# A change to a kernel

A Trainium2 kernel in raw Bass. Each change is traced through the code before it is run; then its result is given, and at the end why.

## The inputs

From the reference program:

~~~python
D_MODEL = 1024
BATCH = 1
SEQ = 512
DEPTH = 1
EPS = 1e-6
MLA_HEADS = 8
MLA_Q_LORA = 256
MLA_KV_LORA = 256
MLA_NOPE = 64
MLA_ROPE = 32
MLA_V = 64
MLA_QK = MLA_NOPE + MLA_ROPE
MLA_W = MLA_HEADS * MLA_V
ROPE_THETA = 10000.0
Q_BLOCK = 128
DN_HEADS = 8
DN_DK = 64
DN_DV = 64
DN_KW = DN_HEADS * DN_DK
DN_VW = DN_HEADS * DN_DV
DN_CONV = 5
DN_CHUNK = 64
MEM_TOKENS = 256
MEM_HEADS = 4
MEM_HD = 128
MEM_W = MEM_HEADS * MEM_HD
N_BRANCH = 3
D_FF = -(-8 * D_MODEL // (3 * 256)) * 256
IN_SIZES = (MLA_Q_LORA, MLA_KV_LORA, MLA_ROPE,
            DN_KW, DN_KW, DN_VW, DN_VW,
            2 * DN_HEADS, 2 * DN_HEADS,
            MEM_W,
            N_BRANCH * D_MODEL)
IN_COLS = sum(IN_SIZES)
kernel_name = "hybrid_mla_gdn_mem_encoder"
_drawn_inputs = setup_inputs
def setup_inputs(seed: int = 0) -> dict:
    key = jax.random.key(seed)
    ks = iter(jax.random.split(key, 40))
    f32 = jnp.float32
    nrm = lambda shape, fan_in: jax.random.normal(next(ks), shape, f32) * (fan_in ** -0.5)
    gain = lambda shape: 1.0 + 0.02 * jax.random.normal(next(ks), shape, f32)
    L = DEPTH
    x = jax.random.normal(next(ks), (BATCH, SEQ, D_MODEL), f32)
    mem = jax.random.normal(next(ks), (BATCH, MEM_TOKENS, D_MODEL), f32)
    positions = (jnp.arange(SEQ, dtype=jnp.int32)[None, :]
                 + jax.random.randint(next(ks), (BATCH, 1), 0, 4096, dtype=jnp.int32))
    a_log = jnp.log(jax.random.uniform(next(ks), (L, 2, DN_HEADS), f32, 1.0, 16.0))
    dt = jnp.exp(jax.random.uniform(next(ks), (L, 2, DN_HEADS), f32,
                                    float(np.log(1e-3)), float(np.log(1e-1))))
    dt_bias = dt + jnp.log(-jnp.expm1(-dt))
    return {
        "x": x,
        "mem": mem,
        "positions": positions,
        "norm_mix": gain((L, D_MODEL)),
        "w_in": nrm((L, D_MODEL, IN_COLS), D_MODEL),
        "mla_q_norm": gain((L, MLA_Q_LORA)),
        "mla_w_uq": nrm((L, MLA_Q_LORA, MLA_HEADS * MLA_QK), MLA_Q_LORA),
        "mla_kv_norm": gain((L, MLA_KV_LORA)),
        "mla_w_ukv": nrm((L, MLA_KV_LORA, MLA_HEADS * (MLA_NOPE + MLA_V)), MLA_KV_LORA),
        "dn_conv": nrm((L, DN_CONV, 2 * DN_KW + DN_VW), DN_CONV),
        "dn_a_log": a_log,
        "dn_dt_bias": dt_bias,
        "dn_out_norm": gain((L, DN_DV)),
        "mem_norm": gain((L, D_MODEL)),
        "mem_w_kv": nrm((L, D_MODEL, 2 * MEM_W), D_MODEL),
        "w_branch_mla": nrm((L, MLA_W, D_MODEL), MLA_W),
        "w_branch_dn": nrm((L, DN_VW, D_MODEL), DN_VW),
        "w_branch_mem": nrm((L, MEM_W, D_MODEL), MEM_W),
        "w_out": nrm((L, D_MODEL, D_MODEL), D_MODEL),
        "norm_ffn": gain((L, D_MODEL)),
        "ffn_w_gate_up": nrm((L, D_MODEL, 2 * D_FF), D_MODEL),
        "ffn_w_down": nrm((L, D_FF, D_MODEL), D_FF),
        "final_norm": gain((D_MODEL,)),
    }
def setup_inputs(seed=0):
    import zlib
    import numpy as np
    out = dict(_drawn_inputs(seed))
    spreads = {}
    factors = {'norm_mix': 4.131,
     'mla_q_norm': 21.451,
     'mla_kv_norm': 23.465,
     'dn_out_norm': 24.93,
     'mem_norm': 29.369,
     'norm_ffn': 13.97,
     'final_norm': 22.575}
    for name, (base, spread) in spreads.items():
        noise = np.random.default_rng([zlib.crc32(name.encode()), seed]).standard_normal(out[name].shape)
        drawn = base * np.exp(spread * noise) if base else spread * noise
        out[name] = __import__('jax').numpy.asarray(drawn.astype(out[name].dtype))
    for name, factor in factors.items():
        out[name] = (out[name] * factor).astype(out[name].dtype)
    return out
~~~

## The kernel

This version passes the check below. Parts that the changes do not touch are left out, as marked.

~~~python
from contextlib import ExitStack
import concourse.bass as bass
from concourse import mybir
import numpy as np
F32 = mybir.dt.float32
F32R = mybir.dt.float32r
BF16 = mybir.dt.bfloat16
I32 = mybir.dt.int32
ALU = mybir.AluOpType
ACT = mybir.ActivationFunctionType
AX = mybir.AxisListType
P = 128
SEQ, D = 512, 1024
NT, KD = SEQ // P, D // P
MEM = 256
NM = MEM // P
EPS = 1e-6
H, NOPE, ROPE, DV = 8, 64, 32, 64
QK = NOPE + ROPE
LORA = 256
MH, MHD = 4, 128
DK = 64
TAPS = 5
CT = 12
# ... lines 25 to 42 left out
V_MIX, V_MEM, V_FFN, V_Q, V_KV, V_CONV = 0, 8, 16, 24, 26, 28
NV = V_CONV + TAPS * CT
# ... lines 45 to 62 left out
def weight_blocks(w_in, w_uq, w_ukv, w_mem, w_br, w_out, w_gu, w_dn):
    def rows(w, c0, n, k0=0, k=KD):
# ... lines 65 to 77 left out
    for i in range(2):
        out.append((("z", i), [rows(w_in, C_Z + 256 * i, 256)], KD, 256))
    for c in range(4):
        for b in range(3):
            out.append((("gate", c, b), [rows(w_in, C_GATE + b * D + 256 * c, 256)], KD, 256))
        for b in range(3):
            out.append((("br", c, b), [rows(w_br[b], 256 * c, 256, k=4)], 4, 256))
    for half in range(2):
        for kk in range(2):
            out.append((("wo", half, kk), [rows(w_out, 512 * half, 512, 4 * kk, 4)], 4, 512))
    for f in range(NF):
        out.append((("gu", f), [rows(w_gu, f * P, P), rows(w_gu, D_FF + f * P, P)], KD, 256))
    for half in range(2):
# ... lines 91 to 94 left out
def psum_uses():
    uses, count, ring = {}, [0] * 8, {}
    def use(key, bank):
        uses[key] = (bank, count[bank])
        count[bank] += 1
    def turn(key, banks):
        n = ring.get(banks, 0)
        ring[banks] = n + 1
        use(key, banks[n % len(banks)])
    low, high, every = (0, 1, 2, 3), (4, 5, 6, 7), tuple(range(8))
# ... lines 105 to 110 stand in the diff
        for t in range(NT):
            turn(("c", cb, t), low)
    for k in range(4):
        turn(("cT", k), high)
    for h in range(MH):
        turn(("mq", h), low)
    for k in range(KD):
# ... lines 118 to 132 left out
    attention("mem", MH, (0, 1, 2))
    for t in range(NT):
        turn(("mem", "oT", t), (3,))
    def heads(which, t):
# ... lines 137 to 227 left out
    for half in range(2):
# ... lines 229 to 235 left out
    for half in range(2):
# ... lines 237 to 239 left out
def hybrid_encoder_kernel(nc, tables, x, mem, positions, norm_mix, w_in, mla_q_norm, mla_w_uq, mla_kv_norm,
# ... lines 241 to 251 left out
    RAW = 3
    ctx = ExitStack()
    with ctx:
# ... lines 255 to 264 left out
        KB = 1024
        ident = put("ident", [P, P])
# ... lines 267 to 279 left out
        vcol = put("vcol", [P, NV])
# ... lines 281 to 289 left out
        small = put("small", [P, 4, 64])
        rstd = put("rstd", [P, 64])
# ... lines 292 to 301 left out
        w_raw = [at(f"w_raw{i}", [P, 2048], F32, ring + 8 * KB * i) for i in range(RAW)]
        w_hi = [at(f"w_hi{i}", [P, 2048], F32R, ring + 8 * KB * (RAW + i)) for i in range(2)]
        w_lo = [at(f"w_lo{i}", [P, 2048], F32R, ring + 8 * KB * (RAW + 2 + i)) for i in range(2)]
# ... lines 305 to 309 left out
        def v(name, shape, kb, dt=F32):
            return at(name, shape, dt, v0 + int(kb * KB))
# ... lines 312 to 315 left out
        x_tok = v("x_tok", [P, NT, D], 56)
        square = v("square", [P, D], 92)
        table_in = v("table_in", [P, MASKS, P], 80)
        vrow = v("vrow", [NV, P], 90)
# ... lines 320 to 360 left out
        Zs = in_ring("Zs", [P, 2, 4, P], 44)
        rhs_rows = in_ring("rhs_rows", [P, 2, 2, 4, P], 48, F32R)
        kb_tok = in_ring("kb_tok", [P, 2, 512], 40)
        block_p = [in_ring("block_p0", [P, 1024], 44), v("block_p1", [P, 1024], 20)]
# ... lines 365 to 370 stand in the diff
        part = v("part", [P, 2, SEQ], 44)
        extra = v("extra", [P, 2, SEQ], 48)
        mT_hi = v("mT_hi", [P, KD, SEQ], 0, F32R)
        mT_lo = v("mT_lo", [P, KD, SEQ], 16, F32R)
        x1 = v("x1", [P, NT, D], 90)
        xs1 = v("xs1", [P, NT, D], 56)
        square3 = v("square3", [P, D], 72)
        act_hi = v("act_hi", [P, NF, SEQ], 0, F32R)
        act_lo = v("act_lo", [P, NF, SEQ], 2 * NF, F32R)
        fin_w = at("fin_w", [P, D], F32, hbase)
        y_out = at("y_out", [P, NT, D], F32, hbase + 4 * KB)
        square4 = at("square4", [P, D], F32, hbase + 20 * KB)
        psum = ctx.enter_context(nc.psum_tensor("psum", [P, 8, 512], F32))
        def sem(name):
            return ctx.enter_context(nc.semaphore(name))
        bank_full = [sem(f"bank_full{i}") for i in range(8)]
        bank_free = [sem(f"bank_free{i}") for i in range(8)]
        w_landed = [sem(f"w_landed{i}") for i in range(RAW)]
        w_hi_done, w_lo_done, w_part_used = sem("w_hi_done"), sem("w_lo_done"), sem("w_part_used")
        act_done, dve_done, pool_done = sem("act_done"), sem("dve_done"), sem("pool_done")
# ... lines 391 to 396 stand in the diff
        out_stored = sem("out_stored")
        consts_ready = sem("consts_ready")
        warm_ready = sem("warm_ready")
        rope_in = sem("rope_in")
        rope_ready = sem("rope_ready")
        ssq_ready = sem("ssq_ready")
        ms_ready = sem("ms_ready")
        root_ready = sem("root_ready")
        xs_ready = sem("xs_ready")
# ... lines 406 to 460 left out
        def bank(key, parts=P, cols=512):
            return psum[0:parts, uses[key][0], 0:cols]
        def claim(pe, key):
            b, n = uses[key]
            if n > 0:
                pe.wait_ge(bank_free[b], n)
        def filled(eng, key):
            b, n = uses[key]
            eng.wait_ge(bank_full[b], n + 1)
        def released(eng, key):
            b, n = uses[key]
            eng.wait_ge(bank_free[b], n + 1)
        def full(key):
            return bank_full[uses[key][0]]
        def free(key):
            return bank_free[uses[key][0]]
        def consumed(eng, n):
            kind, *i = blocks[n][0]
            last = {"dn": lambda: ("dn", 2 * i[0] + 1), "c": lambda: ("c", i[0], NT - 1), "mq": lambda: ("mq", 2 * i[0] + 1),
# ... lines 480 to 488 left out
        def wview(tiles, n):
            k, width = blocks[n][2], blocks[n][3]
            return tiles[n % len(tiles)][:, 0:k * width].rearrange("p (k n) -> p k n", k=k)
        def hi(name):
            return wview(w_hi, index[name])
        def lo(name):
            return wview(w_lo, index[name])
# ... lines 496 to 499 left out
        def f32(ap):
            return ap.bitcast(F32)
        tile_of = lambda g, d: g if d == 0 else NT - 1 - g
        def col(t, d):
# ... lines 504 to 518 stand in the diff
                for g in range(NT):
                    sp.wait_ge(lt_ready, 2 * g + 2)
                    square_of = LT[g][:, :, :, :].rearrange("p u j n -> p (u j) n")
                    for k in range(P // BLOCK):
                        b = slice(BLOCK * k, BLOCK * k + BLOCK)
                        sp.dma_start(block_n[g, :, k].rearrange("h r c -> r h c"), square_of[b, :, b]).then_inc(blocks_out[g], 16)
# ... lines 525 to 529 left out
            def blocks_back(q):
                for g in (2 * q, 2 * q + 1):
                    sp.wait_ge(blocks_out[g], 16 * (P // BLOCK))
                if q > 0:
                    sp.wait_ge(inverse_out[q - 1], 16)
                sp.dma_start(block_in[:, :], block_n[2 * q:2 * q + 2].rearrange("g h k r c -> (g h k) (r c)")).then_inc(blocks_in[q], 16)
            def blocks_inverse(q):
                sp.wait_ge(inverse_ready, q + 1)
                sp.dma_start(block_x[2 * q:2 * q + 2].rearrange("g h k r c -> (g h k) (r c)"), block_in[:, :]).then_inc(inverse_out[q], 16)
                sp.wait_ge(inverse_out[q], 16)
                filled(sp, ("G", NT - 1, 1, 1))
                for g in (2 * q, 2 * q + 1):
                    sp.dma_start(Zcomp[:, g, :, :], block_x[g].rearrange("h k r c -> (k r) h c")).then_inc(inverse_in[g], 16)
            for n, (name, sources, k, width) in enumerate(blocks):
                if n == FIRST_AFTER_DN:
                    move_blocks()
                    filled(sp, ("P1", NT - 2, LEVELS - 1, 1))
                    sp.wait_ge(z0_ready, 2 * NT)
                    sp.wait_ge(zm_ready, 2 * SPAN * (NT - 1) + 2)
                if n == FIRST_AFTER_DN + 1:
                    filled(sp, ("P1", NT - 1, LEVELS - 1, 1))
# ... lines 551 to 560 stand in the diff
                    at_col += c
            ot = out[0].rearrange("(t p) d -> t p d", p=P)
            for t in range(NT):
                sp.wait_ge(y_ready, t + 1)
                sp.dma_start(ot[t], y_out[:, t, :]).then_inc(out_stored, 16)
            sp.wait_ge(out_stored, 16 * NT)
        @block.gpsimd
# ... lines 568 to 573 stand in the diff
            pool.dma_start(freq[:, :], tables[:, NC:NC + ROPE // 2]).then_inc(consts_landed, 16)
            pool.dma_start(rowsel[:, :], tables[:, NC + ROPE // 2:NC + ROPE // 2 + 10]).then_inc(consts_landed, 16)
            pool.dma_start(pos_i[:, :], positions[0].rearrange("(t p) -> p t", p=P)).then_inc(consts_landed, 16)
            pool.dma_start(alog[:, :], dn_a_log[0].rearrange("a b -> (a b)").partition_broadcast(P)).then_inc(consts_landed, 16)
# ... lines 578 to 581 left out
            pool.dma_start(mem_tok[:, :, :], mem[0].rearrange("(t p) d -> p t d", p=P)).then_inc(mem_landed, 16)
            link_n = [0]
            def link(ins):
                link_n[0] += 1
                ins.then_inc(pool_done, 1)
                pool.wait_ge(pool_done, link_n[0])
            def rotate(xh, n, cb, sb, scratch, done, count):
# ... lines 589 to 591 left out
                for dst, half, table in ((t[0], lo_, cb), (t[1], hi_, sb), (t[2], lo_, sb)):
                    link_n[0] += 1
                    pool.tensor_tensor(dst, half, table, ALU.mult).then_inc(pool_done, 1)
                link(pool.tensor_tensor(t[3], hi_, cb, ALU.mult))
# ... lines 596 to 601 stand in the diff
            released(pool, ("mem", "oT", NT - 1))
            for t in range(NT):
                released(pool, ("uqA", t))
                released(pool, ("uqB", t))
# ... lines 606 to 610 left out
            for t in range(NT):
                kv_ = k_tok[:, t, :].rearrange("p (h n) -> p h n", n=DK)
                pool.tensor_tensor(kv_, kv_, heads(rstd[:, 32 + t * 8:32 + t * 8 + 8]), ALU.mult).then_inc(tok_ready, 1)
# ... lines 614 to 628 left out
            def join(g, p):
# ... lines 630 to 632 left out
                pool.tensor_tensor(lt, lt, dec_lo[:, p, :, :], ALU.add).then_inc(lt_ready, 1)
# ... lines 634 to 725 left out
        def _(pe):
            def need(name):
                pe.wait_ge(w_lo_done, index[name] + 1)
# ... lines 729 to 732 left out
            def by_feature(key, wname, c0, a_hi, a_lo, n=SEQ, k_n=KD, source=None):
                claim(pe, key)
                o = bank(key, P, n)
                wh, wl = hi(wname), lo(wname)
# ... lines 737 to 742 stand in the diff
            def by_token(key, wname, c0, c1, a_hi, a_lo, t, k_n=KD, k0=0):
                claim(pe, key)
                o = bank(key, P, c1 - c0)
                wh, wl = hi(wname), lo(wname)
                for k in range(k_n):
# ... lines 748 to 769 stand in the diff
                    by_token(("c", cb, t), ("c", cb), 0, 256, hT_hi, hT_lo, t)
            for i in range(2):
                need(("mq", i))
                for j in range(2):
                    by_feature(("mq", 2 * i + j), ("mq", i), j * P, hT_hi, hT_lo)
            pe.wait_ge(xs_ready, 2 * NT)
            for k in range(4):
                claim(pe, ("cT", k))
                for t in range(NT):
                    m = pe.transpose(bank(("cT", k))[:, t * P:(t + 1) * P], c_tok[:, t, k * P:(k + 1) * P], ident[:, :])
                m.then_inc(full(("cT", k)), 1)
            pe.wait_ge(xs_ready, 2 * NT + NM)
            for k in range(KD):
                claim(pe, ("memT", k))
                for t in range(NM):
                    m = pe.transpose(bank(("memT", k))[:, t * P:(t + 1) * P], mem_tok[:, t, k * P:(k + 1) * P], ident[:, :])
                m.then_inc(full(("memT", k)), 1)
# ... lines 787 to 789 left out
            claim(pe, key)
# ... lines 791 to 794 left out
            m.then_inc(full(key), 1)
            key = ("gtot",)
            claim(pe, key)
            pe.matmul(bank(key, P, 64), ones[:, :], dg[:, 2, :], start=True, stop=True).then_inc(full(key), 1)
# ... lines 799 to 808 left out
            def attention(name, nh, nk, q_of, k_of, v_of, width, beside=lambda n: None):
                total = NT * nh
                cols = nk * P
                def scores(n):
# ... lines 813 to 815 left out
                    pe.matmul(bank(key, P, cols), q_of(h)[:, t * P:(t + 1) * P], k_of(h), start=True,
                              stop=True).then_inc(full(key), 1)
                def turn(n):
# ... lines 819 to 823 left out
                    m.then_inc(full(key), 1)
                def values(n):
# ... lines 826 to 833 left out
                    m.then_inc(full(key) if h == nh - 1 else pv_done, 1)
                def rows(t):
# ... lines 836 to 840 left out
                    m.then_inc(full(key), 1)
# ... lines 842 to 865 left out
            def head_T(which, t, ready):
                pe.wait_ge(ready, t + 1)
                for g in range(2):
# ... lines 869 to 874 left out
                    m.then_inc(full(key), 1)
            def to_tokens(t, pt):
# ... lines 877 to 880 left out
                m.then_inc(full(key), 1)
            def turn_keys(k):
# ... lines 883 to 887 left out
                m.then_inc(full(key), 1)
# ... lines 889 to 908 left out
            def turn_rows():
# ... lines 910 to 914 left out
                m.then_inc(full(key), 1)
            def scaled_keys(g):
                for d in range(2):
# ... lines 918 to 922 left out
                    m.then_inc(full(key), 1)
            def decay(kind, g, p):
                pe.wait_ge(rows_ready, 3)
                for d, key in ((0, ("Df", kind, g, p)), (1, ("Db", kind, g, p))):
                    claim(pe, key)
                    q = slice(32 * tile_of(g, d), 32 * tile_of(g, d) + 32)
                    pe.matmul(bank(key), lhs_rows[q, d, :], rhs_rows[q, d, p, :, :].rearrange("p j n -> p (j n)"), start=True,
                              stop=True).then_inc(full(key), 1)
            def pairs(kind, g, d):
# ... lines 932 to 936 left out
                for j in range(4):
                    for p in range(2):
# ... lines 939 to 943 left out
                        if j == 3:
                            m.then_inc(full(key), 1)
# ... lines 946 to 965 left out
            def first_inverse(g):
                for p in range(2):
# ... lines 968 to 972 left out
                    m.then_inc(full(key), 1)
            def level_first(g, s):
                for p in range(2):
# ... lines 976 to 984 left out
                    m.then_inc(full(key), 1)
# ... lines 986 to 993 left out
            def level_second(g, s):
                for p in range(2):
# ... lines 996 to 1001 left out
                    m.then_inc(zc_step if s < LEVELS - 1 else full(key), 1)
            def level_turn(g, s):
                for p in range(2):
# ... lines 1005 to 1009 left out
                    m.then_inc(full(key), 1)
            def scan_keys(g):
                for d in range(2):
# ... lines 1013 to 1019 left out
                    m.then_inc(full(key), 1)
            def scan_queries(g):
                for d in range(2):
# ... lines 1023 to 1028 left out
                    m.then_inc(full(key), 1)
            def scan_values(g):
                for d in range(2):
# ... lines 1032 to 1041 left out
                    m.then_inc(full(key), 1)
            def scan_outputs(g):
                for d in range(2):
# ... lines 1045 to 1052 left out
                    m.then_inc(full(key), 1)
            def scan_update(g):
                for d in range(2):
# ... lines 1056 to 1062 left out
                    m.then_inc(full(key), 1)
# ... lines 1064 to 1112 left out
            for k in range(4):
# ... lines 1114 to 1117 left out
                m.then_inc(full(key), 1)
# ... lines 1119 to 1128 left out
            for half in range(2):
                for kk in range(2):
# ... lines 1131 to 1134 left out
                    for t in range(NT):
# ... lines 1136 to 1142 left out
                        if kk == 1:
                            m.then_inc(full(key), 1)
                    if kk == 0:
                        m.then_inc(w_part_used, 1)
            def turn_x1(k, t):
# ... lines 1148 to 1150 left out
                if t == NT - 1:
                    m.then_inc(full(("h2T", k)), 1)
            for t in range(NT):
                pe.wait_ge(xs_ready, 2 * NT + NM + t + 1)
# ... lines 1155 to 1163 left out
            for half in range(2):
                for f0 in range(0, NF, 4):
# ... lines 1166 to 1170 left out
                    for t in range(NT):
# ... lines 1172 to 1177 left out
                        if f0 + 4 >= NF:
                            m.then_inc(full(key), 1)
# ... lines 1180 to 1182 left out
        def _(act):
            link_n = [0]
            def link(ins):
                link_n[0] += 1
                ins.then_inc(act_done, 1)
                act.wait_ge(act_done, link_n[0])
            def A(o, i, f=ACT.Copy, **kw):
                return nc.scalar.activation(o, i, f, **kw)
            def prep(name):
                if name is None:
                    return
                n = index[name]
                act.wait_ge(w_landed[n % RAW], 32 * (n // RAW + 1))
                if n >= 2:
                    consumed(act, n - 2)
                size = blocks[n][2] * blocks[n][3]
                A(w_hi[n % 2][:, 0:size], w_raw[n % RAW][:, 0:size]).then_inc(w_hi_done, 1)
# ... lines 1200 to 1203 left out
            def squares(src, scratch, dst):
                if ssq_n[0]:
                    act.wait_ge(ssq_ready, ssq_n[0])
                ssq_n[0] += 1
                A(scratch, src, ACT.Square, accum_out=dst).then_inc(ssq_ready, 1)
            def root(which, out_, in_, t=0):
                act.wait_ge(ms_ready, ROOTS_BEFORE[which] + t + 1)
                A(out_, in_, ACT.Sqrt).then_inc(root_ready, 1)
            warm_n = [0]
            def root_tables():
                warm_n[0] += 1
                A(warm[:, warm_n[0]:warm_n[0] + 1], warm[:, 0:1], ACT.Sqrt)
# ... lines 1216 to 1235 stand in the diff
            A(cos[:, :, :].rearrange("p t w -> p (t w)"), rope_t[:, 1, :], ACT.Sin).then_inc(rope_ready, 1)
            for i in range(6):
                if i > 0:
                    prep(after(("dn", i)))
                for j in range(2):
                    ct = 2 * i + j
                    filled(act, ("dn", ct))
                    c = V_CONV + 2 * CT + ct
                    A(dnT[:, ct, :], bank(("dn", ct)), scale=vcol[:, c:c + 1]).then_inc(conv_first, 1)
                    if ct > 0:
                        released(act, ("dn", ct - 1))
                        A(dnT[:, ct - 1, :], dnT[:, ct - 1, :], ACT.Silu).then_inc(dnT_ready, 1)
            for cb in range(3):
                prep(after(("c", cb)))
                for t in range(NT):
                    key = ("c", cb, t)
                    filled(act, key)
                    if cb < 2:
# ... lines 1254 to 1257 left out
                        ins = A(square[:, 256 * (n % 4):256 * (n % 4) + 256], bank(key, P, 256), ACT.Square,
                                accum_out=small[:, 0, cb * NT + t:cb * NT + t + 1])
# ... lines 1260 to 1277 left out
            A(dg[:, 3, :], dg[:, 1, :], ACT.Exp, scale=-1.0).then_inc(dg_e, 1)
# ... lines 1279 to 1290 left out
            for i in range(4):
                prep(after(("mkv", i)))
                for j in range(2):
                    if i < 2:
                        key, dst, sc = ("mk", 2 * i + j), mkT[:, 2 * i + j, :], MHD ** -0.5
                    else:
                        key, dst, sc = ("mv", i - 2, j), mv_tok[:, j, 256 * (i - 2):256 * (i - 2) + 256], 1.0
# ... lines 1298 to 1300 left out
            def attention(name, nh, nk, base_n, dst, beside=lambda n: None):
                cols = nk * P
# ... lines 1303 to 1383 left out
            def gap(kind, g, p):
# ... lines 1385 to 1388 left out
                A(dec[:, p, :, :], bank(key).rearrange("p (h n) -> p h n", h=4), ACT.Relu, scale=-1.0).then_inc(free(key), 1)
# ... lines 1390 to 1521 left out
            for half in range(2):
                for f0 in range(0, NF, 4):
                    prep(after(("down", half, f0)))
            root_tables()
            for t in range(NT):
                act.wait_ge(x2_ready, NT + t + 1)
                squares(x1[:, t, :], square4[:, :], small[:, 0, t:t + 1])
                root("final", small[:, 2, t:t + 1], small[:, 1, t:t + 1], t)
        @block.vector
        def _(dve):
            link_n = [0]
            def link(ins):
                link_n[0] += 1
                ins.then_inc(dve_done, 1)
                dve.wait_ge(dve_done, link_n[0])
            def tt(o, a, b, op):
                return dve.tensor_tensor(o, a, b, op)
            def prep(name):
                if name is None:
                    return
                n = index[name]
                size = blocks[n][2] * blocks[n][3]
                dve.wait_ge(w_hi_done, n + 1)
                tt(w_lo[n % 2][:, 0:size], w_raw[n % RAW][:, 0:size], f32(w_hi[n % 2][:, 0:size]),
                   ALU.subtract).then_inc(w_lo_done, 1)
# ... lines 1547 to 1575 stand in the diff
            link(dve.tensor_copy(pos_f[:, :], pos_i[:, :]))
            w = ROPE // 2
            ang, turns, half_turn = rope_t[:, 0, :], rope_t[:, 1, :], rope_t[:, 2, :]
            link(tt(ang.rearrange("p (t w) -> p t w", w=w), pos_f[:, :].unsqueeze(2).broadcast_to([P, NT, w]),
                    freq[:, :].unsqueeze(1).broadcast_to([P, NT, w]), ALU.mult))
            for far in (FAR, 1.0):
                link(dve.tensor_scalar(turns, ang, 1.0 / (TWO_PI * far), MAGIC, ALU.mult, ALU.add))
                link(dve.tensor_scalar(turns, turns, -MAGIC, None, ALU.add))
                for piece in (PI_A, PI_B, PI_C):
                    link(dve.scalar_tensor_tensor(out=ang, in0=turns, scalar=-piece * far, in1=ang,
                                                  op0=ALU.mult, op1=ALU.add))
            link(dve.tensor_scalar(turns, ang, np.pi / 2, None, ALU.add))
            link(dve.tensor_scalar(half_turn, turns, float(np.pi), -TWO_PI, ALU.is_gt, ALU.mult))
            link(tt(turns, turns, half_turn, ALU.add))
            link(dve.tensor_scalar(turns, turns, 3.1415925, -3.1415925, ALU.min, ALU.max))
            dve.tensor_scalar(ang, ang, 3.1415925, -3.1415925, ALU.min, ALU.max).then_inc(rope_in, 1)
            for i in range(6):
                if i > 0:
                    prep(after(("dn", i)))
                for j in range(2):
                    ct = 2 * i + j
                    key = ("dn", ct)
                    dve.wait_ge(conv_first, ct + 1)
                    for tap in (0, 1, 3, 4):
                        s = tap - TAPS // 2
                        a, b = max(0, -s), SEQ - max(0, s)
                        c = V_CONV + tap * CT + ct
# ... lines 1603 to 1619 left out
            for t in range(NT):
                dve.tensor_scalar(c_tok[:, t, 0:256], c_tok[:, t, 0:256], rstd[:, t:t + 1], None, ALU.mult)
                dve.tensor_scalar(c_tok[:, t, 256:512], c_tok[:, t, 256:512], rstd[:, NT + t:NT + t + 1], None,
                                  ALU.mult).then_inc(xs_ready, 1)
            dve.wait_ge(ssq_ready, NT + NM)
            rsqrt("mem", slice(32, 32 + NM), D, rstd[:, 32:32 + NM])
            for t in range(NM):
                dve.tensor_scalar(mem_tok[:, t, :], mem_tok[:, t, :], rstd[:, 32 + t:33 + t], None,
                                  ALU.mult).then_inc(xs_ready, 1)
# ... lines 1629 to 1642 left out
            def attention(name, nh, nk, pv_before, beside=lambda n: None):
                cols = nk * P
                width = 512 // nh
# ... lines 1646 to 1649 left out
                    dve.tensor_reduce(smax[:, n % 4:n % 4 + 1], bank((name, "S", n), P, cols), AX.X, ALU.max,
                                      negate=True).then_inc(max_ready, 1)
# ... lines 1652 to 1692 left out
            tt(dg[:, 5, :], dg[:, 1, :], dg[:, 0, :], ALU.subtract).then_inc(gc_ready, 1)
            attention("mem", MH, NM, 0)
            prep(("ukv", 0))
            for t in range(NT):
                for pt in range(2):
                    n = 2 * t + pt
                    released(dve, ("tok", t, pt))
                    dve.tensor_reduce(small[:, 0, pt * 32 + t * 8:pt * 32 + t * 8 + 8],
                                      square2[:, n % 2, :].rearrange("p (h n) -> p h n", n=DK), AX.X,
                                      ALU.add).then_inc(sq_ready, 1)
            dve.wait_ge(sq_ready, 2 * NT)
            rsqrt("qk", slice(0, 64), 1.0, rstd[:, :])
            dve.tensor_scalar(rstd[:, 0:32], rstd[:, 0:32], DK ** -0.5, None, ALU.mult).then_inc(rstd_dn, 1)
# ... lines 1706 to 1719 left out
            for t in range(NT):
# ... lines 1721 to 1724 left out
                dst = qk_tok[:, t % 2, :].rearrange("p (h n) -> p h n", n=QK)
# ... lines 1726 to 1731 left out
                dve.tensor_copy(dst[:, :, NOPE:QK], kr).then_inc(k_placed, 1)
            def quad(key):
                return bank(key).rearrange("p (h n) -> p h n", h=4)
            def rows_split():
# ... lines 1736 to 1739 left out
                dve.tensor_scalar(lhs_rows[:, :, :], two, rowsel[:, 0:1], rowsel[:, 1:2], ALU.mult, ALU.add).then_inc(rows_ready, 1)
# ... lines 1741 to 1747 left out
            def gap(kind, g, p):
# ... lines 1749 to 1751 left out
                dve.scalar_tensor_tensor(out=dec[:, p, :, :], in0=quad(key), scalar=0.0, in1=dec[:, p, :, :], op0=ALU.min,
                                         op1=ALU.subtract).then_inc(free(key), 1)
# ... lines 1754 to 1808 left out
            def block_joined(q):
                link(dve.memset(diag[:, BLOCK:2 * BLOCK, 0:1], 0.0))
                square_of = lambda a: a.rearrange("p (i k) -> p i k", i=BLOCK)
                tt(square_of(block_in[:, :]), square_of(block_fb[:, 0, 0:256]),
                   square_of(block_fb[:, 1, 0:256]).rearrange("p i k -> p k i"), ALU.add).then_inc(inverse_ready, 1)
# ... lines 1814 to 1883 left out
            def scan_keys(g):
                for d in range(2):
# ... lines 1886 to 1890 left out
                    tt(r_tok[:, d, :], r_tok[:, d, :], scaled[d][:, :], ALU.add).then_inc(free(key), 1)
# ... lines 1892 to 1912 left out
            def scan_outputs(g):
                for d in range(2):
# ... lines 1915 to 1918 left out
                    tt(o_tok[:, t, :], bank(key), o_tok[:, t, :], ALU.add).then_inc(free(key), 1)
            def scan_update(g):
                for d in range(2):
# ... lines 1922 to 1925 left out
                    for p in range(2):
                        h = slice(64 * p, 64 * p + 64)
                        src, dst = quad(key)[h, :, h], state[h, d, :, h]
# ... lines 1929 to 1985 left out
            for t in range(NT):
                dve.wait_ge(o_squared, t + 1)
                dve.tensor_reduce(small[:, 0, t * 8:t * 8 + 8], square2[:, t % 2, :].rearrange("p (h n) -> p h n", n=DV),
                                  AX.X, ALU.add).then_inc(sq_ready, 1)
# ... lines 1990 to 1995 left out
            for t in range(NT):
                ov = o_tok[:, t, :].rearrange("p (h n) -> p h n", n=DV)
                tt(ov, ov, heads(rstd[:, 32 + t * 8:32 + t * 8 + 8]), ALU.mult).then_inc(o_norm, 1)
            prep(("gate", 0, 1))
            for b, src in ((0, oT_mla), (2, oT_mem)):
                dve.wait_ge(osplit_hi, 1 + b // 2)
                tt(oT_lo[:, b, :, :], src[:, :, :], f32(oT_hi[:, b, :, :]), ALU.subtract).then_inc(osplit_lo, 1)
# ... lines 2003 to 2012 left out
            tt(oT_lo[:, 1, :, :], oT_dn[:, :, :], f32(oT_hi[:, 1, :, :]), ALU.subtract).then_inc(osplit_lo, 1)
            for c in range(4):
# ... lines 2015 to 2039 left out
                for j in range(2):
                    dve.wait_ge(merge_hi, 2 * c + j + 1)
                    tt(mT_lo[:, 2 * c + j, :], part[:, j, :], f32(mT_hi[:, 2 * c + j, :]), ALU.subtract).then_inc(merge_lo, 1)
# ... lines 2043 to 2055 left out
            for t in range(NT):
                if t + 1 < NT:
                    residual(1, t + 1)
                dve.wait_ge(ssq_ready, NT + NM + t + 1)
                rsqrt("ffn", slice(t, t + 1), D, rstd[:, t:t + 1], t)
                dve.tensor_scalar(xs1[:, t, :], x1[:, t, :], rstd[:, t:t + 1], None, ALU.mult).then_inc(xs_ready, 1)
# ... lines 2062 to 2072 left out
            def add_glu(half, t):
# ... lines 2074 to 2076 left out
                tt(xv, xv, bank(key), ALU.add).then_inc(x2_ready, 1)
# ... lines 2078 to 2083 left out
            for t in range(NT):
                if t + 1 < NT:
                    add_glu(1, t + 1)
                dve.wait_ge(ssq_ready, 2 * NT + NM + t + 1)
# ... lines 2088 to 2108 left out
~~~

## The check

Each version is built for the chip and then run in the instruction-level simulator with its race detector on. The run must end, and the outputs must be finite and agree with the reference within bounds. A version can fail by a data race, a semaphore race, a deadlock, NaN or inf, wrong values, a read of memory that it has not written, or a refusal by the build. The simulator fills memory that was never written with NaN and refuses most reads of bytes that still belong to an earlier tile.

## Change 1, to the kernel above

~~~diff
--- before.py
+++ after.py
@@ -105,6 +105,7 @@
     turn(("vec",), high)
     for k in range(KD):
         turn(("hT", k), every)
+    use(("vec2",), 5)
     for ct in range(CT):
         turn(("dn", ct), low)
     for cb in range(3):
@@ -365,6 +366,7 @@
         block_n = nc.dram_tensor("block_n", (NT, H, P // BLOCK, BLOCK, BLOCK), F32, kind="Internal").ap()
         block_x = nc.dram_tensor("block_x", (NT, H, P // BLOCK, BLOCK, BLOCK), F32, kind="Internal").ap()
         oT_dn = v("oT_dn", [P, 4, SEQ], 0)
+        idle = v("idle", [P, SEQ], 0, F32R)
         oT_hi = v("oT_hi", [P, 3, 4, SEQ], 56, F32R)
         oT_lo = v("oT_lo", [P, 3, 4, SEQ], 80, F32R)
         sig = v("sig", [P, 6, SEQ], 32)
@@ -391,6 +393,13 @@
         x_landed = [sem(f"x_landed{t}") for t in range(NT)]
         consts_landed = sem("consts_landed")
         vec_landed = sem("vec_landed")
+        vec2_landed = sem("vec2_landed")
+        first_landed = sem("first_landed")
+        first_hi = sem("first_hi")
+        first_lo = sem("first_lo")
+        idle_ready = sem("idle_ready")
+        xs_right = sem("xs_right")
+        x_rstd = sem("x_rstd")
         mem_landed = sem("mem_landed")
         x1_landed = sem("x1_landed")
         fin_landed = sem("fin_landed")
@@ -504,15 +513,11 @@
             return t * 16 + d * 8
         VEC_ROWS = [(norm_mix[0], V_MIX, 8), (mem_norm[0], V_MEM, 8), (norm_ffn[0], V_FFN, 8),
                     (mla_q_norm[0], V_Q, 2), (mla_kv_norm[0], V_KV, 2)]
-        ROOTS_BEFORE = {"x": 0, "c": NT, "mem": NT + 1, "qk": NT + 2, "o": NT + 3, "ffn": NT + 4, "final": 2 * NT + 4}
+        ROOTS_BEFORE = {"x": 0, "c": 2, "mem": 3, "qk": 4, "o": 5, "ffn": 6, "final": NT + 6}
         block = ctx.enter_context(nc.Block())
         @block.sync
         def _(sp):
             xt = x[0].rearrange("(t p) d -> t p d", p=P)
-            sp.dma_start(ident[:, :], tables[:, 0:P]).then_inc(vec_landed, 16)
-            for a, r, n in VEC_ROWS:
-                sp.dma_start(vrow[r:r + n, :], a.rearrange("(r p) -> r p", p=P)).then_inc(vec_landed, 16)
-            sp.dma_start(vrow[V_CONV:NV, :], dn_conv[0].rearrange("j (r p) -> (j r) p", p=P)).then_inc(vec_landed, 16)
             for t in range(NT):
                 sp.dma_start(x_tok[:, t, :], xt[t]).then_inc(x_landed[t], 16)
             def move_blocks():
@@ -551,10 +556,16 @@
                     sp.wait_ge(tri_ready, 8 * NT)
                 if n == FIRST_AFTER_DN + 2:
                     filled(sp, ("Zc", NT - 1, 1))
+                if n == RAW:
+                    sp.wait_ge(first_lo, 1)
                 if n >= RAW:
                     sp.wait_ge(w_lo_done, n - RAW + 1)
                 at_col = 0
                 dst = w_raw[n % RAW][:, 0:k * width].rearrange("p (k n) -> p k n", k=k)
+                if n == 0:
+                    sp.dma_start(dst[:, 0:k // 2, :], sources[0][:, 0:k // 2, :]).then_inc(first_landed, 16)
+                    sp.dma_start(dst[:, k // 2:k, :], sources[0][:, k // 2:k, :]).then_inc(w_landed[0], 32)
+                    continue
                 for s in sources:
                     c = s.shape[2]
                     sp.dma_start(dst[:, :, at_col:at_col + c], s).then_inc(w_landed[n % RAW], 32 // len(sources))
@@ -568,6 +579,10 @@
         def _(pool):
             NC = 4 * P + MASKS * P
             pool.memset(warm[:, 0:1], 1.0).then_inc(warm_ready, 1)
+            for a, r, n in VEC_ROWS[1:]:
+                pool.dma_start(vrow[r:r + n, :], a.rearrange("(r p) -> r p", p=P)).then_inc(vec2_landed, 16)
+            pool.dma_start(vrow[V_CONV:NV, :], dn_conv[0].rearrange("j (r p) -> (j r) p", p=P)).then_inc(vec2_landed, 16)
+            pool.wait_ge(w_landed[0], 32)
             pool.dma_start(table_in[:, :, :], tables[:, 4 * P:NC].rearrange("p (a b) -> p a b", b=P)).then_inc(consts_landed, 16)
             pool.dma_start(upto[:, :, :], tables[:, P:3 * P].rearrange("p (a b) -> p a b", b=P)).then_inc(consts_landed, 16)
             pool.dma_start(ones[:, :], tables[:, 3 * P:4 * P]).then_inc(consts_landed, 16)
@@ -596,6 +611,9 @@
                 link(pool.tensor_tensor(lo_, t[0], t[1], ALU.subtract))
                 pool.tensor_tensor(hi_, t[2], t[3], ALU.add).then_inc(done, 1)
                 pool.wait_ge(done, count)
+            half = slice(KD // 2 * 256, KD * 256)
+            pool.wait_ge(w_hi_done, 1)
+            pool.tensor_tensor(w_lo[0][:, half], w_raw[0][:, half], f32(w_hi[0][:, half]), ALU.subtract).then_inc(w_lo_done, 1)
             pool.wait_ge(rope_ready, 2)
             released(pool, ("c", 2, NT - 1))
             rotate(krab[:, :, 0:ROPE], NT, cos[:, :, :], sin[:, :, :], rope_k, kr_roped, 1)
@@ -737,6 +755,8 @@
                 for k in range(k_n):
                     if source:
                         released(pe, (source, k))
+                    if wname == ("dn", 0) and c0 == 0 and k == k_n // 2:
+                        need(wname)
                     m = product(o, wh[:, k, c0:c0 + P], wl[:, k, c0:c0 + P], a_hi[:, k, 0:n], a_lo[:, k, 0:n],
                                 k == 0, k == k_n - 1)
                 m.then_inc(full(key), 1)
@@ -748,22 +768,37 @@
                     m = product(o, a_hi[:, k0 + k, t * P:(t + 1) * P], a_lo[:, k0 + k, t * P:(t + 1) * P],
                                 wh[:, k, c0:c1], wl[:, k, c0:c1], k == 0, k == k_n - 1)
                 m.then_inc(full(key), 1)
-            pe.wait_ge(vec_landed, 16 * 7)
+            def idle_products(n):
+                for i in range(n):
+                    pe.matmul(bank(("hT", KD - 1)), idle[:, 0:P], idle[:, :], start=True, stop=True)
+            pe.wait_ge(idle_ready, 1)
+            idle_products(6)
+            pe.wait_ge(vec_landed, 16 * 2)
             claim(pe, ("vec",))
-            pe.transpose(bank(("vec",), P, NV), vrow[:, :], ident[0:NV, 0:NV]).then_inc(full(("vec",)), 1)
+            pe.transpose(bank(("vec",), P, V_MEM), vrow[0:V_MEM, :], ident[0:V_MEM, 0:V_MEM]).then_inc(full(("vec",)), 1)
+            idle_products(14)
             for t in range(NT):
                 pe.wait_ge(xs_ready, t + 1)
                 for k in range(KD):
+                    if (t, k) == (NT - 1, KD // 2):
+                        pe.wait_ge(xs_right, 1)
                     if t == 0:
                         claim(pe, ("hT", k))
                     m = pe.transpose(bank(("hT", k))[:, t * P:(t + 1) * P], x_tok[:, t, k * P:(k + 1) * P], ident[:, :])
                     if t == NT - 1:
                         m.then_inc(full(("hT", k)), 1)
             for i in range(6):
-                need(("dn", i))
+                if i == 0:
+                    pe.wait_ge(first_lo, 1)
+                else:
+                    need(("dn", i))
                 for j in range(2):
                     by_feature(("dn", 2 * i + j), ("dn", i), j * P, hT_hi, hT_lo,
                                    source="hT" if (i, j) == (0, 0) else None)
+                    if (i, j) == (0, 0):
+                        pe.wait_ge(vec2_landed, 16 * 5)
+                        claim(pe, ("vec2",))
+                        pe.transpose(bank(("vec2",), P, NV), vrow[:, :], ident[0:NV, 0:NV]).then_inc(full(("vec2",)), 1)
             for cb in range(3):
                 need(("c", cb))
                 for t in range(NT):
@@ -1216,20 +1251,35 @@
             def split_T(key, dst, vec, cols=SEQ):
                 filled(act, key)
                 A(dst, bank(key, P, cols), scale=vcol[:, vec:vec + 1]).then_inc(split_hi, 1)
+            act.dma_start(ident[:, :], tables[:, 0:P]).then_inc(vec_landed, 16)
+            a, r, n = VEC_ROWS[0]
+            act.dma_start(vrow[r:r + n, :], a.rearrange("(r p) -> r p", p=P)).then_inc(vec_landed, 16)
             act.wait_ge(warm_ready, 1)
             root_tables()
             for t in range(NT):
                 act.wait_ge(x_landed[t], 16)
                 squares(x_tok[:, t, :], square[:, :], small[:, 0, t:t + 1])
-                root("x", small[:, 2, t:t + 1], small[:, 1, t:t + 1], t)
-            filled(act, ("vec",))
-            ins = A(vcol[:, :], bank(("vec",), P, NV))
-            ins.then_inc(free(("vec",)), 1)
+                if t == 0:
+                    filled(act, ("vec",))
+                    ins = A(vcol[:, 0:V_MEM], bank(("vec",), P, V_MEM))
+                    ins.then_inc(free(("vec",)), 1)
+                if t % 2 == 1:
+                    root("x", small[:, 2, t - 1:t + 1], small[:, 1, t - 1:t + 1], t // 2)
+            def first_weights(k0, landed, target, done):
+                act.wait_ge(landed, target)
+                c = slice(k0 * 256, (k0 + KD // 2) * 256)
+                A(w_hi[0][:, c], w_raw[0][:, c]).then_inc(done, 1)
+            first_weights(0, first_landed, 16, first_hi)
+            act.wait_ge(x_rstd, 2)
+            A(x_tok[:, NT - 1, D // 2:D], x_tok[:, NT - 1, D // 2:D], scale=rstd[:, NT - 1:NT]).then_inc(xs_right, 1)
+            first_weights(KD // 2, w_landed[0], 32, w_hi_done)
             released(act, ("vec",))
-            prep(("dn", 0))
             for k in range(KD):
                 split_T(("hT", k), hT_hi[:, k, :], V_MIX + k)
             prep(("dn", 1))
+            filled(act, ("vec2",))
+            A(vcol[:, V_MEM:NV], bank(("vec2",), P, NV)[:, V_MEM:NV]).then_inc(free(("vec2",)), 1)
+            released(act, ("vec2",))
             act.wait_ge(rope_in, 1)
             w = NT * ROPE // 2
             A(sin[:, :, :].rearrange("p t w -> p (t w)"), rope_t[:, 0, :], ACT.Sin).then_inc(rope_ready, 1)
@@ -1547,29 +1597,49 @@
             def after(name):
                 n = index[name] + 1
                 return blocks[n][0] if n < len(blocks) and n != FIRST_AFTER_DN else None
-            def rsqrt(which, cols, width, dst, t=0):
+            def mean_squares(cols, width, squared=0):
+                if squared:
+                    dve.wait_ge(ssq_ready, squared)
+                dve.tensor_scalar(small[:, 1, cols], small[:, 0, cols], 1.0 / width, EPS, ALU.mult, ALU.add).then_inc(ms_ready, 1)
+            def rsqrt(which, cols, width, dst, t=0, done=None, begun=False):
                 ssq, ms, root, tmp = (small[:, i, cols] for i in range(4))
-                ins = dve.tensor_scalar(ms, ssq, 1.0 / width, EPS, ALU.mult, ALU.add)
-                ins.then_inc(ms_ready, 1)
+                if not begun:
+                    mean_squares(cols, width)
                 dve.wait_ge(root_ready, ROOTS_BEFORE[which] + t + 1)
                 link(dve.reciprocal(root, root))
                 link(tt(tmp, root, root, ALU.mult))
                 link(tt(tmp, tmp, ms, ALU.mult))
                 link(dve.tensor_scalar(tmp, tmp, -0.5, 1.5, ALU.mult, ALU.add))
-                link(tt(dst, root, tmp, ALU.mult))
+                ins = tt(dst, root, tmp, ALU.mult)
+                if done:
+                    ins.then_inc(done, 1)
+                else:
+                    link(ins)
             def split_T(n, key, dst_hi, dst_lo, vec, cols=SEQ):
                 dve.wait_ge(split_hi, n + 1)
                 ins = dve.scalar_tensor_tensor(out=dst_lo, in0=bank(key, P, cols), scalar=vcol[:, vec:vec + 1],
                                                in1=f32(dst_hi), op0=ALU.mult, op1=ALU.subtract)
                 ins.then_inc(free(key), 1)
-            for t in range(NT):
-                dve.wait_ge(ssq_ready, t + 1)
-                rsqrt("x", slice(t, t + 1), D, rstd[:, t:t + 1], t)
-                dve.tensor_scalar(x_tok[:, t, :], x_tok[:, t, :], rstd[:, t:t + 1], None, ALU.mult).then_inc(xs_ready, 1)
+            dve.memset(f32(idle[:, :]), 0.0).then_inc(idle_ready, 1)
+            def scaled_x(t, n=D):
+                dve.tensor_scalar(x_tok[:, t, 0:n], x_tok[:, t, 0:n], rstd[:, t:t + 1], None, ALU.mult).then_inc(xs_ready, 1)
+            dve.wait_ge(ssq_ready, 2)
+            rsqrt("x", slice(0, 2), D, rstd[:, 0:2], 0, x_rstd)
+            dve.wait_ge(x_rstd, 1)
+            scaled_x(0)
+            mean_squares(slice(2, 4), D, 4)
+            scaled_x(1)
+            rsqrt("x", slice(2, 4), D, rstd[:, 2:4], 1, x_rstd, True)
+            dve.wait_ge(x_rstd, 2)
+            scaled_x(2)
+            scaled_x(3, D // 2)
             released(dve, ("vec",))
-            prep(("dn", 0))
+            half = slice(0, KD // 2 * 256)
+            dve.wait_ge(first_hi, 1)
+            tt(w_lo[0][:, half], w_raw[0][:, half], f32(w_hi[0][:, half]), ALU.subtract).then_inc(first_lo, 1)
             for k in range(KD):
                 split_T(k, ("hT", k), hT_hi[:, k, :], hT_lo[:, k, :], V_MIX + k)
+            dve.wait_ge(w_lo_done, 1)
             prep(("dn", 1))
             dve.wait_ge(consts_landed, 16 * 10)
             dve.tensor_copy(masks[:, :, :], table_in[:, :, :]).then_inc(consts_ready, 1)
~~~

### Trace

1. Hunks in order.
 - `psum_uses`: `use(("vec2",), 5)` after the hT turns.
 - `idle`: F32R [P, 512], 2 KiB at v offset 0.
 - Semaphores: `vec2_landed`, `first_landed`, `first_hi`, `first_lo`, `idle_ready`, `xs_right`, `x_rstd`.
 - `ROOTS_BEFORE`: the x entry now stands for 2 roots.
 - SP: loses the ident/vrow loads; block 0 is loaded in two halves; extra wait at n == RAW.
 - Pool: loads 4 VEC_ROWS and the conv rows, waits for `w_landed[0]`, later computes the second half of `w_lo[0]`.
 - PE: a mid-loop `need`, idle matmuls, a small `vec` transpose, `xs_right`, `first_lo`, the `vec2` transpose.
 - ACT: loads ident and vrow rows 0 to 7, evacuates `vec` in t == 0, paired roots, half weights, scales the right half of x tile 3, evacuates `vec2`.
 - DVE: paired rsqrt, idle memset, half of `w_lo[0]`, wait for `w_lo_done`.

2. Bank counts. `vec` is the first printed `high` turn, so bank 4 if nothing precedes it. hT k takes banks 0 to 7. On that count hT 4 is (4, 1), hT 5 is (5, 0), vec2 is (5, 1). `claim(pe, ("vec2",))` waits bank_free[5] >= 1, met by DVE's split of hT 5. ACT's `filled` waits bank_full[5] >= 2, and `released(act, ("vec2",))` waits bank_free[5] >= 2. Could the two increments of bank_free[5], from DVE and ACT, swap? ACT needs the transpose, which needs DVE's release. Ordered. Later bank 5 users take n >= 2 because `count[5]` moved. Closed.

3. Idle matmuls write `bank(("hT", KD - 1))`, bank 7, with no claim. Does anyone hold bank 7 then? hT 7 is its first printed use, and `vec` sits in another bank. The later transposes into bank 7 come from PE too; the Trainium skill's TensorE page states that matmuls start and complete in program order. Operands: `dve.memset(f32(idle[:, :]), 0.0).then_inc(idle_ready, 1)` covers all 512 columns before `pe.wait_ge(idle_ready, 1)`. The memset writes through an F32 view while PE reads F32R; zero is exact in both, and no printed line shows the builder objecting. Overlap at v 0: the placement of hT_hi is left out. If it starts there, ACT's first write waits for bank_full of hT 0, incremented by a t = 3 transpose issued after all 20 idle matmuls. Ordered.

4. `vec`. ACT's two DMAs give `vec_landed` 32, matching `16 * 2`. The transpose reads vrow rows 0 to 7 with ident[0:8, 0:8], output [128, 8]. ACT copies `vcol[:, 0:V_MEM]`, exactly the V_MIX columns that split_T uses. DVE waits `released(dve, ("vec",))`. PE's `claim` of hT 4 waits for that same copy, which ACT makes in t == 0, after squares 0 and before any root. No cycle.

5. `vec2`. Pool loads 4 + 1 pieces, 80 in total, matching `16 * 5`. Transposing all 88 rows also reads rows 0 to 7, already waited for through `vec_landed`. Could vrow be overwritten before this later read? It spans 90 to 90.5 KiB; square starts at 92, x_tok covers 56 to 72, and table_in starts at 80 with MASKS not printed. x1 at 90 comes much later. The places of dnT, c_tok and mem_tok are left out; nothing printed lands on vrow before the read. First reader of the conv columns: ACT's `scale=vcol[:, c:c + 1]`, after `released(act, ("vec2",))`. DVE's taps come after `conv_first`. Closed on printed lines.

6. Roots and rstd. ACT t = 1: root 0 waits ms_ready >= 1. DVE waits ssq_ready >= 2, increments ms_ready, then waits root_ready >= 1. ACT t = 2, 3 need no more of DVE before squares 4. DVE's `mean_squares(slice(2, 4), D, 4)` makes ms_ready 2; root 1 waits for 2; root_ready 2 releases DVE. Then "c" is 2, so its wait is 3; mem 4, qk 5, o 6, ffn 7 to 10, and final begins at NT + 6 = 10, so 11. The sequence is gapless. With `begun=True` no second mean is made. DVE reads ms again only after root_ready, which follows ms_ready through ACT, so the same-engine read is ordered. rstd[:, 0:2] is guarded by `dve.wait_ge(x_rstd, 1)` and [2:4] by value 2.

7. x tiles. xs_ready still gets four increments, so later counts such as `2 * NT` hold. Tile 3: DVE scales columns 0:512, ACT scales 512:1024 after `act.wait_ge(x_rstd, 2)`. PE at (3, 4) reads column 512 first, after `pe.wait_ge(xs_right, 1)`. For k = 0 to 3 xs_ready >= 4 suffices. The squares that read those columns ended before ssq_ready 4. Closed.

8. Block 0. With k = 8 and width 256, half is 1024 columns. The first DMA raises first_landed to 16; the second raises w_landed[0] to 32, so n = 3 reaches 64 as `prep` expects. ACT writes hi 0:1024 (first_hi), then hi 1024:2048 (w_hi_done 1). DVE writes lo 0:1024 (first_lo); Pool writes lo 1024:2048 (w_lo_done 1), all in SBUF, so Pool's lack of PSUM access is not involved. The definition line of block 0 is left out; `by_feature` with `j * P` for two j fits width 256.

9. Can w_lo_done reach 1 by another route? DVE's prep(("dn", 1)) would increment it, but `dve.wait_ge(w_lo_done, 1)` precedes that. PE starts dn 0 on first_lo and at k == 4 calls `need(wname)` for >= 1, so both halves are covered; j = 1 comes after. SP's refill at n == 3 waits first_lo and w_lo_done >= 1: both readers of w_raw[0] finished, ACT's before them. A later overwrite of w_hi[0] goes through `consumed(act, 0)`. Closed.

10. Deadlock walk. ACT: vec, squares, roots, first half, x_rstd 2, second half, splits, prep dn 1, vec2. DVE: scales, first_lo (needs only ACT's first_hi), splits, w_lo_done. Pool: its DMAs wait for w_landed[0], an SP load with no wait before it; lines 578 to 581 are left out; then w_hi_done 1, which does not depend on Pool. PE: dn 0 needs DVE's splits and Pool's half, then vec2_landed; ACT waits for vec2 only after finishing all splits and prep dn 1. DVE's prep dn 1 needs w_hi_done 2, issued by ACT before the vec2 wait. No cycle.

11. Removed waits. `16 * 7` on vec_landed is replaced, and no other printed wait uses it. consts_landed keeps its count of 10, since none of its DMAs moved out.

12. Weighing. The riskiest new access is Pool's write of the upper half of `w_lo[0]`, shared with DVE on one counter; `dve.wait_ge(w_lo_done, 1)` and the mid-loop `need(wname)` close it. The late vrow read is second, open only to unseen placements. Every count resolves, so the forecast is a pass, with residual risk in the F32R memset view and the omitted addresses.

Verdict before the run: it passes the check (chance of passing: 83 in 100).

### Result

The version passed the check. It also gave the right result on a Trainium2 chip.

## Why change 1 passed

A near version failed with a data race:

~~~text
RaceCondition: Single-core race (core 0)
WRITE(w_raw0_82) without proper synchronization with prior op READ(w_raw0_82) which is DVE instruction #18, but this WRITE is only synchronized with DVE instructions through #15. The current op is SDMA packets on HWDGE queue of SP (qSPDynamicHW) engines 0,1,2,3,4,5,6,7,8,9,10,11,12,13,14,15 (#8 on engine 0).
Prior Instruction I-7995 : DVE TensorTensor wait:S[first_hi]>=1 out=[dt.float32r@w_lo0_87_set:[[2048, 128], [1, 1024]]] in=[dt.float32@w_raw0_82_set:[[2048, 128], [1, 1024]], dt.float32@w_hi0_85_set:[[2048, 128], [1, 1024]]] op=AluOpType.subtract  update:S[first_lo]++1
[cut]
~~~

From that version to this one:

~~~diff
--- before.py
+++ after.py
@@ -557,4 +557,6 @@
                 if n == FIRST_AFTER_DN + 2:
                     filled(sp, ("Zc", NT - 1, 1))
+                if n == RAW:
+                    sp.wait_ge(first_lo, 1)
                 if n >= RAW:
                     sp.wait_ge(w_lo_done, n - RAW + 1)
~~~

The most fragile place is the refill of `w_raw[0]` by SP at n = 3. For block 0, `w_lo[0]` is now made in two parts: DVE reads `w_raw[0]` columns 0 to 1023 and increments `first_lo`, while Pool reads columns 1024 to 2047 and increments `w_lo_done`. The ordinary wait, `sp.wait_ge(w_lo_done, n - RAW + 1)`, asks for 1 at n = 3. Pool alone supplies that 1, and it waits for `w_hi_done`, not for DVE's half. So `if n == RAW:` with `sp.wait_ge(first_lo, 1)` is what puts DVE's read before the new load.

The near version lacks exactly those two lines. Its message names the earlier read I-7995, a DVE subtract that waits for `first_hi`, reads 1024 columns of `w_raw0_82` and updates `first_lo`. The later write is a DMA on SP's queue, ordered only through DVE instruction #15 while the read is #18. The message does not number the block; n = 3 is likely.

The rule comes from the code and the message: a buffer read by two engines other than the one that issues the refill may be refilled only after a wait that covers each reader. PE's reads of block 0 are covered by `pe.wait_ge(first_lo, 1)` and by `need(wname)` at `k == k_n // 2`; `dve.wait_ge(w_lo_done, 1)` keeps DVE's next increment of that counter behind Pool's.

The trace in hindsight. The forecast was right. Step 9 decided it: "SP's refill at n == 3 waits first_lo and w_lo_done >= 1", which is the order that the near version lacks. Step 12 ranked Pool's write of `w_lo[0]` as riskiest and did not repeat this refill.

Step 10 is false in "its DMAs wait for w_landed[0]": Pool issues five `vec2_landed` loads before `pool.wait_ge(w_landed[0], 32)`; only the later loads follow it. It is also false in "which does not depend on Pool": ACT reaches `w_hi_done` only after `act.wait_ge(warm_ready, 1)`, which Pool's memset supplies before any wait of Pool's. The deadlock finding stands.

Steps 3, 5, 8 and 10 rested partly on left-out lines: the place of `hT_hi`, unseen buffers beside `vrow`, block 0's definition, and some Pool lines. The pass settles these for the simulator, and the F32R memset view of step 12 too; the correct chip result is one separate run.

To carry over. When a conversion that freed a buffer through one semaphore is split between two engines with separate semaphores, check that the refill of the source buffer waits for both readers, not only the one that still increments the old counter.
